# Adaptive-norm block: differential attention, mLSTM, gated merge and feed-forward

A Trainium2 kernel in Tile, and a series of changes to it. Each change is traced through the code, then its result is given.

The kernel splits the fp32 operands of its main matmuls into a high and a low part and sums three products in PSUM; large projections run as `Group` objects of seven products, `p1` to `p7`. `weave` interleaves a list of main steps with a list of filler steps, so code order mixes projections, the sixteen `ada` conditioning units, gate units and the mLSTM and attention cores. Each `ada` unit has a `gather`, which accumulates a tile `ac` on the vector engine, and a `total`, which reduces it by matmul and stores into `gt_d` or `shf`. SBUF and PSUM tiles share a few slots per tag and take them in code order, while intermediate results pass through DRAM tiles such as `sga_d`, `mv_d` and `gt_d`. Semaphores are generated from the recorded accesses to each tile.

## The inputs

The reference program's inputs, by name, type and shape:

~~~text
x: float32 [1, 1024, 1024]
c: float32 [1, 1024]
w_ada: float32 [1, 1024, 6144]
b_ada: float32 [1, 6144]
norm_mix_g: float32 [1, 1024]
norm_ffn_g: float32 [1, 1024]
w_in: float32 [1, 1024, 9224]
b_igate: float32 [1, 4]
b_fgate: float32 [1, 4]
qn_g: float32 [1, 64]
kn_g: float32 [1, 64]
lam_qk: float32 [1, 4, 64]
subln_g: float32 [1, 128]
rel_table: float32 [32, 8]
conv_w: float32 [1, 4, 2048]
conv_b: float32 [1, 2048]
mhn_g: float32 [1, 256]
w_a: float32 [1, 1024, 1024]
w_m: float32 [1, 1024, 1024]
w_out: float32 [1, 1024, 1024]
w_ff1: float32 [1, 1024, 4096]
w_ff2: float32 [1, 4096, 1024]
~~~

## The kernel

This version passes the check below. Parts that the changes do not touch are left out, as marked.

~~~python
import math
from contextlib import ExitStack
import concourse.bass as bass
import concourse.tile as tile
from concourse import mybir
from concourse._compat import with_exitstack
F32 = mybir.dt.float32
F32R = mybir.dt.float32r
BF16 = mybir.dt.bfloat16
AF = mybir.ActivationFunctionType
ALU = mybir.AluOpType
AX = mybir.AxisListType
PSUM = bass.MemoryType.PSUM
DRAM = bass.MemoryType.DRAM
P = 128
S = 1024
D = 1024
NT = S // P
KT = D // P
AH = 8
MH = 4
DFF = 4096
EPS = 1e-6
NEG = -1.0e30
LAM_INIT = 0.8 - 0.6 * math.exp(-0.3 * 0)
C_AQ, C_AK, C_AV = 0, 1024, 2048
C_MQ, C_MK, C_MV, C_MO = 3072, 4096, 5120, 6144
C_MG = 7168
C_GA, C_GM = 7176, 8200
# ... lines 30 to 37 left out
):
# ... lines 39 to 41 left out
    cp = ctx.enter_context(tc.tile_pool(name="cp", bufs=1))
    dp = ctx.enter_context(tc.tile_pool(name="dp", bufs=1, space=DRAM))
    wp = ctx.enter_context(tc.tile_pool(name="wp", bufs=2))
    xp = ctx.enter_context(tc.tile_pool(name="xp", bufs=4))
    sp = ctx.enter_context(tc.tile_pool(name="sp", bufs=1))
    pp = ctx.enter_context(tc.tile_pool(name="pp", bufs=1, space=PSUM))
    BUFS = {"v": 4, "r": 8, "e": 4, "u": 2, "b": 2, "f": 5, "m": 4}
    def wt(tag, shape, name, dt=F32):
        return sp.tile(shape, dt, name=name, tag=tag, bufs=BUFS[tag])
    def bank(tag, name):
        return pp.tile([P, 512], F32, name=name, tag=tag, bufs={"mm": 2, "pa": 3, "pb": 3}[tag])
    ya_d = dp.tile([D, S], F32, name="ya_d")
    ym_d = dp.tile([D, S], F32, name="ym_d")
    sga_d = dp.tile([D, S], F32, name="sga_d")
    sgm_d = dp.tile([D, S], F32, name="sgm_d")
    mb_d = dp.tile([D, S], F32, name="mb_d")
    mq_d = dp.tile([2 * D, S], F32, name="mq_d")
    mv_d = dp.tile([S, D], F32, name="mv_d")
    mo_d = dp.tile([S, D], F32, name="mo_d")
    av_d = dp.tile([S, D], F32, name="av_d")
    gs_d = dp.tile([16, S], F32, name="gs_d")
    xn_d = dp.tile([S, D], F32, name="xn_d")
    gt_d = dp.tile([2, P, D], F32, name="gt_d")
    ub_d = dp.tile([AH, S + P], F32, name="ub_d")
    ea_d = dp.tile([32, S], F32, name="ea_d")
    ksq = cp.tile([P, 3, P], F32, name="ksq")
# ... lines 68 to 72 left out
    class Params:
        def __init__(self, name, n):
            self.n, self.r = n, 0
            self.rows = wt("u", [n, P], name + "r")
            self.cols = cp.tile([P, n], F32, name=name)
        def add(self, src, n):
            r = self.r
            pin(nc.sync.dma_start(self.rows[r:r + n, 0:src.shape[-1]], src))
            self.r += n
            return self.cols[:, r:r + n]
        def turn(self):
            tp = bank("pb", "tp")
            nc.tensor.transpose(tp[:, 0:self.n], self.rows, ident[0:self.n, 0:self.n])
            nc.vector.tensor_copy(self.cols, tp[:, 0:self.n])
    def row(v):
        return v.rearrange("o (k p) -> (o k) p", p=P)
# ... lines 89 to 92 left out
    nhalf = cp.tile([P, 16], F32, name="nhalf")
    nc.vector.memset(nhalf, -0.5)
    cond = cp.tile([P, KT], F32, name="cond")
    shf = cp.tile([P, 2, KT], F32, name="shf")
    gsf = cp.tile([P, KT], F32, name="gsf")
    nlam = cp.tile([P, 1], F32, name="nlam")
    cold = cp.tile([P, NT, MH], F32, name="cold")
    colo = cp.tile([P, NT, MH], F32, name="colo")
    emn = cp.tile([P, NT, MH], F32, name="emn")
    wk = cp.tile([P, 3, 2, MH], F32, name="wk")
    at = cp.tile([P, 3, 2, MH], F32, name="at")
    dec = cp.tile([P, 2, MH], F32, name="dec")
    turn = [0]
    def split_lo(dst, src, hi, pool=None):
        if pool is None:
            turn[0] += 1
            pool = turn[0] % 2
        return (nc.gpsimd if pool else nc.vector).tensor_tensor(dst, src, hi.bitcast(F32), op=ALU.subtract)
    def load_w(parts, n, pool=None, factor=None):
        hi = wp.tile([P, 2048], F32R, name="w_hi", tag="wh")
        lo = wp.tile([P, 2048], F32R, name="w_lo", tag="wl")
        for q, (src, sel) in enumerate(parts):
            st = wp.tile([P, 1024], F32, name="w_st", tag="ws", bufs=2)
# ... lines 116 to 124 left out
    def rows_of(n):
        return [(lambda v, q=q: v[:, q * n // 2:(q + 1) * n // 2, :]) for q in range(2)]
    def load_cols(w, c0, pool=None, factor=None):
        src = w[:, c0:c0 + 256].rearrange("(k p) c -> p k c", p=P)
        return load_w([(f(src), f) for f in rows_of(KT)], KT, pool, factor)
    def mm3(o, ah, al, bh, bl, first, last):
        nc.tensor.matmul(o, lhsT=ah, rhs=bh, start=first, stop=False)
        nc.tensor.matmul(o, lhsT=ah, rhs=bl, start=False, stop=False)
        nc.tensor.matmul(o, lhsT=al, rhs=bh, start=False, stop=last)
    class ActX:
        def __init__(self, name):
            self.t = [[xp.tile([P, 4, S], F32R, name=f"{name}{r}{i}", tag="x") for i in range(2)] for r in range(2)]
        def at(self, k, t0, n):
            return tuple(self.t[r][k // 4][:, k % 4, t0:t0 + n] for r in range(2))
    class ActY:
        def __init__(self, name):
            self.h = [wt("r", [P, S], f"{name}h{k}", F32R) for k in range(8)]
            self.l = [wt("v" if k < 4 else "e", [P, S], f"{name}l{k}", F32R) for k in range(8)]
        def at(self, k, t0, n):
            return self.h[k][:, t0:t0 + n], self.l[k][:, t0:t0 + n]
    plan = []
    def ahead():
        if plan and not callable(plan[0]):
            return
        if plan:
            plan[0] = (plan[0](),)
    def next_w(more=True):
        ahead()
        w = plan.pop(0)[0]
        if more:
            ahead()
        return w
    def proj_tok(a, w, o, j):
        for k in range(KT):
            ah, al = a.at(k, j * P, P)
            mm3(o, ah, al, w[0][:, k, :], w[1][:, k, :], k == 0, k == KT - 1)
    def proj_feat(a, w, o, c0, t0, n=512):
        for k in range(KT):
            bh, bl = a.at(k, t0, n)
            mm3(o, w[0][:, k, c0:c0 + P], w[1][:, k, c0:c0 + P], bh, bl, k == 0, k == KT - 1)
    def feat_steps(a, get_w, c0, t0, tag, out):
        box = []
        def step(q):
            if not q:
                box.append(bank(tag, "ps"))
            w = get_w()
            for k in range(q * KT // 2, (q + 1) * KT // 2):
                bh, bl = a.at(k, t0, 512)
                mm3(box[0], w[0][:, k, c0:c0 + P], w[1][:, k, c0:c0 + P], bh, bl, k == 0, k == KT - 1)
            if q == 2 - 1:
                out(box[0])
        return [lambda q=q: step(q) for q in range(2)]
    def tok_steps(a, get_w, j, tag, out):
# ... lines 178 to 187 left out
        return [lambda t=t, q=q: step(t, q) for t in range(2) for q in range(1)]
    def once(load):
        box = []
        def get():
            if not box:
                box.append(load())
            return box[0]
        return get
    def rsqrt(dst, src, n, scale):
        nc.vector.tensor_scalar(dst, src, scale, EPS, op0=ALU.mult, op1=ALU.add)
        nc.gpsimd.tensor_tensor(dst, dst, nhalf[:, 0:n], op=ALU.pow)
    def rsqrt_newton(dst, src, n, scale):
        nt = cp.tile([P, 2, 16], F32, name="nt", tag="nt", bufs=2)
# ... lines 201 to 207 left out
    def run(steps):
        for f in steps:
            f()
    def weave(main, filler):
        done = 0
        for i, f in enumerate(main):
            f()
            want = (i + 1) * len(filler) // len(main)
            run(filler[done:want])
            done = want
    load = [0.0, 0.0]
    def busy(n):
        load[0] += n
    def passed(n):
        load[:] = [max(0.0, v - n) for v in load]
    def pick(pool=None, n=1):
        if pool is None:
            pool = load[1] + 3 * n < load[0] + n
        load[int(pool)] += 3 * n if pool else n
        return pool
    def sub(o, a, b, pool=None, n=1):
        (nc.gpsimd if pick(pool, n) else nc.vector).tensor_tensor(o, a, b, op=ALU.subtract)
    def add(o, a, b, pool=None, n=1):
        (nc.gpsimd if pick(pool, n) else nc.vector).tensor_tensor(o, a, b, op=ALU.add)
    def parts(dst, src, pool=None, n=1):
        nc.scalar.activation(dst[0], src, AF.Copy)
        split_lo(dst[1], src, dst[0], pick(pool, n))
# ... lines 235 to 243 left out
    def ws_tile():
        return wp.tile([P, 1024], F32, name="w_st", tag="ws", bufs=2)
    def w_tile():
        wturn[0] += 1
        return wp.tile([P, 2048], F32R, name="w_op", tag="wh" if wturn[0] % 2 else "wl")
    B = {}
    class Group:
        def __init__(self, w, cs, n, raw, m7="m"):
            self.w, self.cs, self.n, self.raw, self.a, self.m7_tag = w, cs, n, raw, {}, m7
            self.ns = range(n // P)
            self.m1, self.m7, self.pa, self.pb, self.pc = {}, {}, {}, {}, {}
# ... lines 255 to 270 left out
        def operand(self, i, t, src):
            parts((t[:, 0], t[:, 1]), src, *self.pool, n=self.n // P)
            self.a[i] = lambda k: (t[:, 0, k, :], t[:, 1, k, :])
        pool = (None, True,)[1:]
        def load(self):
            st, n, (c0, c1) = [], self.n, self.cs
            for q in range(2):
# ... lines 278 to 312 left out
        def s3(self):
            return wt("f", [P, 4, P], "s3")
        def p1(self):
            for n in self.ns:
                self.pa[n] = bank("mm", "pa1")
                self.m1[n] = wt("m", [P, 512], "m1")
                self.prod(1, n, self.pa[n], True)
                nc.scalar.activation(self.m1[n], self.pa[n], AF.Copy)
        def p2(self):
            for n in self.ns:
                self.prod(2, n, self.pa[n], False)
                self.out(0, 0, n, self.pa[n], None, None)
# ... lines 325 to 330 left out
        def p5(self):
            for n in self.ns:
                self.pb[n] = bank("pa", "pb5")
                self.prod(5, n, self.pb[n], True)
                add(self.m7[n], self.pb[n], self.m7[n], False)
# ... lines 336 to 341 left out
        def p3(self):
            for n in self.ns:
                self.prod(3, n, self.pb[n], False)
                self.out(0, 1, n, self.pb[n], self.m1[n], None)
        def p4(self):
            for n in self.ns:
                self.prod(4, n, self.pc[n], False)
                self.out(1, 0, n, self.pc[n], self.m1[n], self.m1[n])
        def all(self, filler=()):
            self.load()
            self.weights((1, 7, 2, 5, 6, 3, 4))
            weave([self.p1, self.p7, self.p2, self.p5, self.p6, self.p3, self.p4], filler)
    hT = ActX("hT")
    th = cp.tile([P, KT], F32, name="th")
# ... lines 356 to 358 left out
    ssx = cp.tile([P, NT], F32, name="ssx")
    shg = cp.tile([P, 2, KT], F32, name="shg")
    gsc = cp.tile([P, KT], F32, name="gsc")
# ... lines 362 to 364 left out
    def x_square(j):
        xt = xs[j] = wt("v", [P, D], "xt")
        nc.sync.dma_start(xt, x2[j * P:(j + 1) * P, :])
        jk = wt("f", [P, D], "jk", BF16)
        pin(nc.scalar.activation(jk, xt, AF.Square, accum_out=ssx[:, j:j + 1]))
    def x_rms(j):
        v = ssx[:, j:j + 1]
        pin(nc.vector.tensor_scalar(v, v, 1.0 / D, EPS, op0=ALU.mult, op1=ALU.add))
        pin(nc.gpsimd.tensor_tensor(v, v, nhalf[:, 0:1], op=ALU.pow))
    def x_turn(j):
        xt = xs.pop(j)
        pin(nc.vector.tensor_scalar(xt, xt, ssx[:, j:j + 1], None, op0=ALU.mult))
        tps[j] = [bank("pa" if q else "pb", "tp") for q in range(2)]
        for k in range(KT):
            nc.tensor.transpose(tps[j][k // 4][:, (k % 4) * P:(k % 4 + 1) * P], xt[:, k * P:(k + 1) * P], ident)
    def x_out(j):
        for q, tp in enumerate(tps.pop(j)):
            pin((nc.vector.tensor_copy if q else nc.scalar.copy)(
                xT[q][j // 2][:, :, (j % 2) * P:(j % 2 + 1) * P], tp.rearrange("p (k t) -> p k t", k=4)
            ))
    def load_mod(q, j):
# ... lines 386 to 393 left out
        else:
# ... lines 395 to 400 left out
            pin(nc.scalar.activation(wa[:, 1, :], wa[:, 1, :], AF.Copy, scale=cond[:, j:j + 1]))
            pin(nc.gpsimd.tensor_tensor(a[:, 1, :], wa[:, 1, :], a[:, 1, :], op=ALU.add))
    def modulate(q):
        ks = slice(q * 4, q * 4 + 4)
        mod = bank("pa", "mod")
        for s in range(8):
            nc.tensor.matmul(
                mod[:, 2 * s:2 * s + 2], lhsT=mods[q][:, s // 4, (s % 4) * P:(s % 4 + 1) * P], rhs=ones[:, 0:2],
                start=True, stop=True,
            )
        nc.vector.tensor_tensor(
# ... lines 412 to 433 left out
    gb = cp.tile([P, 8], F32, name="gb")
    def first_unit(wgs):
# ... lines 436 to 438 left out
        def half(q, js=range(NT)):
            ks = range(q * 4, q * 4 + 4)
            for j in js:
                o = ops[j // 2][:, (j % 2) * 256:(j % 2) * 256 + 256]
                for k in ks:
                    a = hT.at(k, j * P, P)
                    for ra, rb in ((0, 0), (0, 1), (1, 0)):
                        nc.tensor.matmul(
                            o, lhsT=a[ra], rhs=w[rb][:, k, :], start=k == 0 and ra == rb and j % 2 == 0,
                            stop=k == KT - 1 and ra == 1, skip_group_check=True,
                        )
                if q and j % 2:
                    out_gate(ops[j // 2], 0, j // 2)
                if j % 4 == 3:
                    for k in ks:
                        b = hT.at(k, (j // 4) * 512, 512)
                        nc.tensor.matmul(
                            gps[j // 4][0:16, :], lhsT=wgs[:, k, :], rhs=b[0], start=k == 0, stop=False,
                            skip_group_check=True,
                        )
                        nc.tensor.matmul(
                            gps[j // 4][0:8, :], lhsT=wgs[:, k, 0:8], rhs=b[1], start=False, stop=k == KT - 1,
                            skip_group_check=True,
                        )
        return half, gps
    def out_gate(ps, h, g, into=None):
        mo = wt("m", [P, 512], "mo") if into is None else into
        nc.scalar.activation(mo, ps, AF.Tanh, scale=0.5)
        nc.vector.tensor_scalar(mo, mo, 0.5, 0.5, op0=ALU.mult, op1=ALU.add)
        busy(1)
        nc.sync.dma_start(tok_rows(mo_d, h * 256, g), mo.rearrange("p (t c) -> p t c", t=2))
    def tok_rows(d, c0, g):
        return d[g * 256:(g + 1) * 256, c0:c0 + 256].rearrange("(t p) c -> p t c", p=P)
    def gate_rows(gps):
        gs = wt("b", [16, S], "gs")
        for i in range(2):
            nc.scalar.copy(gs[:, i * 512:(i + 1) * 512], gps[i][0:16, :])
        nc.sync.dma_start(gs_d, gs)
    def ml_gates():
        z = wt("f", [P, NT, 8], "z")
        gs = wt("b", [16, S], "gs")
        nc.sync.dma_start(gs, gs_d)
        yield
        tp = bank("pa", "tp")
        for t in range(NT):
# ... lines 484 to 488 left out
        lcol = cp.tile([P, NT, MH], F32, name="lcol")
        nc.scalar.activation(lcol, zf, AF.Abs)
        nc.scalar.activation(lcol, lcol, AF.Exp, scale=-1.0)
        nc.scalar.activation(lcol, lcol, AF.Ln, bias=ones[:, 0:1])
        nc.vector.scalar_tensor_tensor(lcol, zf, 0.0, lcol, op0=ALU.min, op1=ALU.subtract)
        nc.vector.tensor_copy(cold, z[:, :, 0:4])
        rep = wt("f", [P, NT, 2, 8, MH], "rep")
        for r, v in enumerate((lcol, cold)):
            nc.vector.tensor_copy(rep[:, :, r, :, :], v.unsqueeze(2).to_broadcast([P, NT, 8, MH]))
        lf = wt("v", [32, S], "lf")
        zi = wt("v", [32, S], "zi")
        mt = wt("v", [32, S], "mt")
        yield
        for q in range(2):
            tp = bank("pb", "tp")
            for t in range(4):
                nc.tensor.transpose(
                    tp[0:64, t * P:(t + 1) * P], rep[:, q * 4 + t, :, :, :].rearrange("p r i h -> p (r i h)"), ident
                )
            nc.vector.tensor_copy(lf[:, q * 512:(q + 1) * 512], tp[0:32, :])
            nc.scalar.copy(zi[:, q * 512:(q + 1) * 512], tp[32:64, :])
        nc.vector.tensor_tensor_scan(mt, lf, zi, 0.0, op0=ALU.add, op1=ALU.max)
        k0 = wt("e", [32, S], "k0")
        k1 = wt("e", [32, S], "k1")
        nc.sync.dma_start(k0, k_rows[0])
        nc.sync.dma_start(k1, k_rows[1])
        zf = wt("v", [32, S], "zf")
        nc.vector.tensor_tensor(zf, lf, k0, op=ALU.mult)
        nc.vector.tensor_tensor_scan(zf, k1, zf, 0.0, op0=ALU.mult, op1=ALU.add)
        nc.vector.tensor_tensor(zf, zf, mt, op=ALU.subtract)
        nc.sync.dma_start(ea_d, zf)
        yield
        tp = bank("pb", "tp")
        for t in range(NT):
            nc.tensor.transpose(tp[:, t * 32:(t + 1) * 32], mt[:, t * P:(t + 1) * P], ident[0:32, 0:32])
        mcol = wt("f", [P, NT, MH], "mcol")
        nc.vector.tensor_copy(mcol, tp[:, 0:256].rearrange("p (t r) -> p t r", r=32)[:, :, 0:4])
        nc.vector.tensor_scalar(emn, mcol, -1.0, 88.0, op0=ALU.mult, op1=ALU.min)
        nc.scalar.activation(emn, emn, AF.Exp)
        lps = bank("pb", "lps")
        flat = lambda t: t.rearrange("p t h -> p (t h)")
        for q, (m, v) in enumerate(((tri_le, lcol), (ones, lcol), (end_row, mcol))):
            nc.tensor.matmul(lps[:, q * 32:(q + 1) * 32], lhsT=m, rhs=flat(v), start=True, stop=True)
        ll = wt("f", [P, 3, NT, MH], "ll")
        nc.vector.tensor_copy(ll.rearrange("p q t h -> p (q t h)"), lps[:, 0:96])
        cs, tot, end = ll[:, 0], ll[:, 1], ll[:, 2]
# ... lines 535 to 539 left out
            nc.vector.tensor_tensor(at[:, :, b, :], at[:, :, b, :], end[:, 1:7:2, :], op=ALU.add)
        nc.vector.tensor_tensor(wk[:, :, 0, :], wk[:, :, 0, :], tot[:, 1:7:2, :], op=ALU.add)
        nc.vector.tensor_tensor(at[:, :, 1, :], at[:, :, 1, :], tot[:, 2:8:2, :], op=ALU.add)
        nc.vector.tensor_tensor(dec, tot[:, 2:6:2, :], tot[:, 3:7:2, :], op=ALU.add)
        nc.vector.tensor_tensor(dec, dec, end[:, 1:5:2, :], op=ALU.add)
        nc.vector.tensor_tensor(dec, dec, end[:, 3:7:2, :], op=ALU.subtract)
        for v in (wk, at, dec):
            nc.scalar.activation(v, v, AF.Exp)
    def ada_unit(u):
        c0 = 2048 + u * 256
        box = []
        def gather():
            ac = wt("f", [P, 256], "ac")
            box.append(ac)
            src = w_ada[0][:, c0:c0 + 256].rearrange("(k p) c -> p k c", p=P)
            for q in range(2):
                stv = cr[1].rearrange("p (k c) -> p k c", k=4)
                nc.sync.dma_start(stv, src[:, q * 4:q * 4 + 4, :])
                for k in range(4):
                    kk = q * 4 + k
                    if kk == 0:
                        nc.vector.tensor_scalar(ac, stv[:, k, :], cond[:, 0:1], None, op0=ALU.mult)
                    else:
                        nc.vector.scalar_tensor_tensor(
                            ac, stv[:, k, :], cond[:, kk:kk + 1], ac, op0=ALU.mult, op1=ALU.add
                        )
        def total():
            ac = box[0]
            ps = bank("pa", "adp")
            if u < 4 or u >= 12:
                nc.tensor.matmul(ps[:, 0:256], lhsT=ones, rhs=ac, start=True, stop=True)
                br = wt("f", [P, 256], "br")
                nc.sync.dma_start(br, bass.AP(tensor=b_ada.tensor, offset=b_ada.offset + c0, ap=[[0, P], [1, 256]]))
                nc.vector.tensor_tensor(br, ps[:, 0:256], br, op=ALU.add)
                i, cc = (0, u * 256) if u < 4 else (1, (u - 12) * 256)
                nc.gpsimd.dma_start(gt_d[i, :, cc:cc + 256], br)
            else:
                for t in range(2):
                    nc.tensor.matmul(
                        ps[:, 2 * t:2 * t + 2], lhsT=ac[:, t * P:(t + 1) * P], rhs=ones[:, 0:2], start=True, stop=True
                    )
                s0 = (u - 4) * 2
                nc.vector.tensor_tensor(
                    shf.rearrange("p s k -> p (s k)")[:, s0:s0 + 2], ps[:, 0:4:2],
                    bada[:, 3:5, :].rearrange("p s k -> p (s k)")[:, s0:s0 + 2], op=ALU.add,
                )
        return gather, total
    def gate_unit(i):
        dst = (sga_d, sgm_d)[i // 4]
        f = (i % 4) * 256
        get_w = once(next_w)
        def out(ps, t, t0):
            sg = wt("f", [P, 512], "sg")
            nc.scalar.copy(sg, ps)
            nc.sync.dma_start(dst[f + t * P:f + (t + 1) * P, t0:t0 + 512], sg)
        return sum((
            feat_steps(hT, get_w, t * P, t0, "mm", lambda ps, t=t, t0=t0: out(ps, t, t0))
            for t in range(2) for t0 in (0, 512)
        ), [])
    class Conv(Group):
        def __init__(self, i, h):
            c0 = (C_MQ, C_MK)[i] + h * 256
            super().__init__(w_in[0], (c0, c0 + P), P, ws_tile)
            self.i, self.ch = i, i * 8 + h * 2
        pool = (None, True,)[1:]
        def out(self, t, hf, n, a, b, into):
            c = crow[t][:, hf * 512:hf * 512 + 512]
            if b is None:
                nc.scalar.activation(c, a, AF.Copy)
            else:
                add(c, a, b, None if (t, hf) == (1, 1) else False)
            if (t, hf) in ((0, 1), (1, 0)):
                self.conv(t)
        def conv(self, t):
            ch, u = self.ch + t, crow[t]
            scl = (0.5, 0.5 / 16.0)[self.i]
            ac = wt("b", [P, S], "cv")
            nc.scalar.activation(ac, u, AF.Identity, bias=cvb[:, ch:ch + 1], scale=cvw[:, 3, ch:ch + 1])
            for s in range(1, 4):
                nc.vector.scalar_tensor_tensor(
                    ac[:, s:S], u[:, 0:S - s], cvw[:, 3 - s, ch:ch + 1], ac[:, s:S], op0=ALU.mult, op1=ALU.add
                )
            nc.scalar.activation(u, ac, AF.Tanh, scale=0.5 / scl)
            nc.vector.scalar_tensor_tensor(ac, u, 1.0, ac, op0=ALU.add, op1=ALU.mult)
            busy(8)
            nc.sync.dma_start(mq_d[ch * P:(ch + 1) * P, :], ac)
    class Tok(Group):
        def __init__(self, *what):
            cols = {"v": C_MV, "o": C_MO, "a": C_AV}
            self.what, self.n_raw = what, 0
            super().__init__(w_in[0], [cols[w] + h * 256 for w, h in what], 2 * P, self.raw_tile)
        pool = (None,)[1:]
        def raw_tile(self):
            self.n_raw += 1
            return ws_tile() if self.n_raw < 3 else wt("b", [P, 1024], "w_st")
        def s3(self):
            return cr[0].rearrange("p (k c) -> p k c", k=4)
        def out(self, t, hf, n, a, b, into):
            (kind, h), g = self.what[t], hf * 2 + n
            c = into
            if b is not None:
                if c is None:
                    c = wt("f", [P, 512], "c")
                add(c, a, b, None if (t, hf) == (1, 1) else False)
            if kind == "o":
                if c is None:
                    c = wt("f", [P, 512], "c")
                    out_gate(a, h, g, c)
                else:
                    out_gate(c, h, g, c)
                return
            if c is None:
                c = wt("f", [P, 512], "c")
                nc.scalar.activation(c, a, AF.Copy)
            nc.sync.dma_start(tok_rows(mv_d if kind == "v" else av_d, h * 256, g), c.rearrange("p (t c) -> p t c", t=2))
    def ml_in(h, hd):
        def half(hf):
            if hf == 0:
                hd.update(qk={}, kc=[wt("b", [P, S], "kc") for _ in range(2)], v=[], o=[])
                for t in range(2):
                    nc.sync.dma_start(hd["kc"][t], mq_d[D + (h * 2 + t) * P:D + (h * 2 + t + 1) * P, :])
            ts_ = slice(hf * 512, hf * 512 + 512)
            q = wt("u", [P, 2, 512], "qr")
            nc.sync.dma_start(q, mq_d[h * 256:(h + 1) * 256, ts_].rearrange("(t p) s -> p t s", p=P))
            for i in (1, 0):
                for t in range(2):
                    d = hd["qk"][i, t, hf] = wt("r", [P, 2, 512], "qk", F32R)
                    parts((d[:, 0, :], d[:, 1, :]), hd["kc"][t][:, ts_] if i else q[:, t, :])
        def vals(g):
            if g % 2 == 0:
                hd["vr"] = wt("u", [P, 2, 2, 256], "vr")
                nc.sync.dma_start(
                    hd["vr"], mv_d[g * 256:(g + 2) * 256, h * 256:(h + 1) * 256].rearrange("(g t p) c -> p g t c", p=P, t=2)
                )
            vr = hd["vr"][:, g % 2]
            vt = wt("v", [P, 2, 2, 258], "vt", F32R)
            parts((vt[:, :, 0, 0:256], vt[:, :, 1, 0:256]), vr)
            nc.gpsimd.memset(vt[:, :, 0, 256:258].bitcast(F32), 1.0)
            nc.gpsimd.memset(vt[:, :, 1, 256:258].bitcast(F32), 0.0)
            hd["v"].append(vt)
            mo = wt("m", [P, 2, 256], "mo")
            nc.sync.dma_start(mo, tok_rows(mo_d, h * 256, g))
            hd["o"].append(mo)
        return half, vals
    def ml_core(h, hd, more):
        state = {}
        def pre(g):
# ... lines 687 to 695 left out
            for b in range(2):
                blk = ex[:, b, b * P:(b + 1) * P]
                nc.gpsimd.affine_select(
                    blk, blk, pattern=[[1, P]], compare_op=ALU.is_ge, fill=NEG, base=0, channel_multiplier=-1
                )
                nc.scalar.activation(blk, blk, AF.Exp, bias=cold[:, 2 * g + b, h:h + 1])
            nc.scalar.activation(ex[:, 0, P:256], ex[:, 0, P:256], AF.Exp, bias=colo[:, 2 * g, h:h + 1])
            nc.gpsimd.memset(ex[:, 1, 0:P], 0.0)
        def weights(g):
            ex = state.pop(("ex", g))
            st = bank("pa", "st")
            tg = slice(g % 2 * 256, g % 2 * 256 + 256)
            for b in range(2):
                ss = slice((g % 2 * 2 + b) * P, (g % 2 * 2 + b + 1) * P)
                for k in range(2):
                    q, kk = hd["qk"][0, k, g // 2], hd["qk"][1, k, g // 2]
                    mm3(st[:, b * 256:(b + 1) * 256], kk[:, 0, ss], kk[:, 1, ss], q[:, 0, tg], q[:, 1, tg], k == 0, k == 1)
            exf = ex.rearrange("p b t -> p (b t)")
            nc.vector.tensor_tensor(exf, st, exf, op=ALU.mult)
            sw = wt("e", [P, 2, 512], "sw", F32R)
            nc.scalar.activation(sw[:, 0, :], exf, AF.Copy)
# ... lines 717 to 776 left out
        def norm(g):
# ... lines 778 to 780 left out
            ssh = cp.tile([P, 2], F32, name="ssh", tag="ssh", bufs=2)
            for tt in range(2):
# ... lines 783 to 787 left out
                dn = cp.tile([P, 1], F32, name="dn", tag="dn", bufs=2)
# ... lines 789 to 814 left out
        def step(f, g):
            return lambda: f(g)
# ... lines 817 to 826 left out
    def at_start():
# ... lines 828 to 833 left out
        lsum = cp.tile([P, 2], F32, name="lsum")
# ... lines 835 to 839 left out
        relt = cp.tile([32, AH], F32, name="relt")
# ... lines 841 to 852 left out
    def at_qk(h, hd):
        get_w = once(next_w)
        hd["raw"] = {}
        def out(ps, hf, jj):
            if jj == 0:
                hd["raw"][hf] = wt("u", [P, 4, 256], "raw")
            nc.scalar.copy(hd["raw"][hf][:, jj * 2:jj * 2 + 2, :], ps.rearrange("p (t c) -> p t c", t=2))
        return sum((
            tok_steps(hT, get_w, hf * 4 + jj * 2, "mm", lambda ps, hf=hf, jj=jj: out(ps, hf, jj))
            for hf in range(2) for jj in range(2)
        ), [])
# ... lines 864 to 885 left out
    def at_prep(h, hd):
        hd["q"] = {}
        def norm(hf):
# ... lines 889 to 897 left out
            rr = cp.tile([P, 16], F32, name="rr", tag="rr", bufs=2)
# ... lines 899 to 927 left out
    def at_core(h, hd, vts):
        state = {}
        def soft(qi):
            hf, q4 = qi // 4, qi % 4
            n = (qi + 1) * P
            mneg = cp.tile([P, 4], F32, name="mneg", tag="mneg", bufs=3)
            ssum = cp.tile([P, 4], F32, name="ssum", tag="ssum", bufs=3)
# ... lines 935 to 980 left out
        def sums(qi):
            hf, q4 = qi // 4, qi % 4
            if q4 == 0:
                state["y", hf] = (wt("m", [P, 4, P], "yt"), cp.tile([P, 4], F32, name="ssy", tag="ssy", bufs=2))
# ... lines 985 to 1022 left out
    def reload(a, src, pool=None):
        def step(t0, k):
            st = wp.tile([P, 2, 512], F32, name="w_st", tag="ws", bufs=2)
# ... lines 1026 to 1030 left out
        return [lambda t0=t0, k=k: step(t0, k) for t0 in (0, 512) for k in range(0, KT, 2)]
    def gated(src, f0, t0):
        sg = wt("f", [P, 512], "sg")
        nc.sync.dma_start(sg, src[f0:f0 + P, t0:t0 + 512])
        nc.scalar.activation(sg, sg, AF.Tanh, scale=0.5)
        def out(ps):
            nc.vector.scalar_tensor_tensor(sg, sg, 1.0, ps, op0=ALU.add, op1=ALU.mult)
            return sg
        return out
    def m_unit(ym, u):
        get_w = once(next_w)
        def part(t, t0):
            f0 = u * 256 + t * P
            box = []
# ... lines 1045 to 1048 left out
            def start():
                box.append(gated(sgm_d, f0, t0))
                steps[0]()
            return [start] + steps[1:]
        return sum((part(t, t0) for t0 in (0, 512) for t in range(2)), [])
    def cols(c0, pool=None):
        plan.append(lambda: load_cols(w_in[0], c0, pool))
    def gate_cols(i):
        cols((C_GA, C_GM)[i // 4] + (i % 4) * 256, True)
    def qk_cols(h):
        srcs = [
            w_in[0][:, c0 + h * P:c0 + (h + 1) * P].rearrange("(k p) c -> p k c", p=P) for c0 in (C_AQ, C_AK)
        ]
        plan.append(lambda: load_w([(srcs[q], lambda v, q=q: v[:, :, q * P:(q + 1) * P]) for q in range(2)], KT, True))
    AT_GATES = {2: 5, 4: 6, 6: 7}
# ... lines 1064 to 1067 left out
    for h in range(AH):
        if h % 2 == 0 and h // 2 not in (0,):
            cols(C_AV + h * P, True)
        if h + 1 < AH:
            qk_cols(h + 1)
        if h in AT_GATES:
            gate_cols(AT_GATES[h])
    for u in range(4):
        plan.append(lambda u=u: load_cols(w_m[0], u * 256, True))
    ada = [ada_unit(u) for u in range(16)]
    for j in range(NT + 3):
        if j < NT:
# ... lines 1080 to 1088 left out
        if j == 2:
# ... lines 1090 to 1101 left out
            nc.vector.tensor_tensor(wgs[:, :, 8:16], wg, wgs[:, :, 0:8].bitcast(F32), op=ALU.subtract)
            for i, g in enumerate((b_igate, b_fgate)):
                pin(nc.sync.dma_start(
                    gb[:, 4 * i:4 * i + 4], bass.AP(tensor=g.tensor, offset=g.offset, ap=[[0, P], [1, 4]])
# ... lines 1106 to 1148 left out
    right(4, "rruu")
    cr = [wt("r", [P, S], "crow") for _ in range(2)]
    crow = cr
    toks = ((("v", 0), ("v", 1)), (("v", 2), ("v", 3)), (("o", 1), ("o", 2)), (("o", 3), ("a", 0)))
    extra = [[] for _ in range(7 * len(toks))]
    na = 0
    while na < 16 and na * 2 + 6 < len(extra):
        extra[na * 2].append(ada[na][0])
        extra[na * 2 + 6].append(ada[na][1])
        na += 1
    extra = [lambda v=v: run(v) for v in extra]
    for q, what in enumerate(toks):
        Tok(*what).all(extra[q * 7:q * 7 + 7])
    for h in range(MH):
        for i in range(2):
            Conv(i, h).all()
    ahead()
    qg = cp.tile([P, 2], F32, name="qg")
    for i, g in enumerate((qn_g, kn_g)):
        for hf in range(2):
            nc.sync.dma_start(qg[hf * 64:(hf + 1) * 64, i:i + 1], g.rearrange("o d -> d o"))
    late = []
    heads = [dict() for _ in range(AH)]
    mls = [dict() for _ in range(MH)]
    mg = ml_gates()
    units = sum((gate_unit(i) for i in range(1)), [])
    for i in range(len(units)):
        if i in (0, 3, 6):
            next(mg, None)
        units[i]()
    for _ in mg:
        pass
    first, vals = ml_in(0, mls[0])
    first(0)
    vals(0)
    vals(1)
    for h in range(MH):
        first(1)
        vals(2)
        vals(3)
        nxt = ml_in(h + 1, mls[h + 1]) if h < MH - 1 else None
        core, nlate = ml_core(h, mls[h], nxt)
        filler = late + gate_unit(h + 1)
        more = ada[na + h::MH]
        for u, (gather, total) in enumerate(more):
            filler.insert(len(filler) * (2 * u + 1) // (2 * len(more) + 1), gather)
            filler.insert(len(filler) * (2 * u + 2) // (2 * len(more) + 1), total)
        if h == MH - 1:
            filler += [at_start] + at_qk(0, heads[0])
        weave(core, filler)
        late = nlate
        if nxt:
            first, vals = nxt
    vts = []
    run(at_v(0, vts) + late + at_prep(0, heads[0]))
    late = []
    for h in range(AH):
        core, nlate = at_core(h, heads[h], vts)
        filler = list(late)
        if h + 1 < AH:
            filler += at_qk(h + 1, heads[h + 1])
            if h in AT_GATES:
                filler += gate_unit(AT_GATES[h])
            filler += at_prep(h + 1, heads[h + 1])
        else:
            ym = ActX("ym")
            units = sum((m_unit(ym, u) for u in range(4)), [])
            filler += reload(ym, ym_d, True) + units[0:12 * 2]
        weave(core, filler)
        late = nlate
        if h % 2 and h + 1 < AH:
            vts = []
            run(at_v(h + 1, vts))
    class Chunks:
        def __init__(self, xs):
            self.n, self.jobs, self.made, self.tmp = 0, [], 0, {}
            us = [wt(t, [P, 2, 512], "s_op", F32R) for t in ("u", "u", "b", "b")]
            self.s = [
                lambda k: (us[k][:, 0, :], us[k][:, 1, :]), lambda k: (xs[:, k, 0, :], xs[:, k, 1, :]),
            ]
            self.t = [self.t_set() for _ in range(2)]
            self.sets = 0
        def t_set(self):
            ts = [
                wp.tile([P, 2048], F32R, name="t_op", tag=t).rearrange("p (k r c) -> p k r c", k=2, r=2)
# ... lines 1234 to 1236 left out
        def add(self, order, left, right, out):
            self.jobs += [(i, order, left, right, out) for i in order]
        def prep(self):
            n = self.made
            if n >= len(self.jobs):
                return
            self.made += 1
# ... lines 1244 to 1290 left out
        def run(self):
            i, order, _, _, out = self.jobs[self.n]
            s, t = self.s[self.n % 2], self.t[self.n % 2]
            self.n += 1
            if i in (1, 5, 6, 7):
                tags = ("pb", "pb", "pb", "pa") if self.sets % 2 else ("mm", "mm", "pa", "pa")
                self.sets += 1
                bs = [bank(b, "cps") for b in tags]
                if i != 6:
                    setattr(self, {1: "p2", 5: "p3", 7: "p4"}[i], bs)
            else:
                bs = getattr(self, f"p{i}")
            for j in range(4):
                mm_block(bs[j], lambda k: tuple(v[:, j * P:(j + 1) * P] for v in s(k)), t, i in (1, 5, 6, 7))
                out(i, j, bs[j])
                passed(4.3)
    ORDER_X = (1, 7, 2, 4, 5, 6, 3)
    ORDER_Y = (1, 2, 5, 6, 3, 7, 4)
    def quad(t):
        return lambda k: (t[k][:, 0:512], t[4 + k][:, 0:512], t[k][:, 512:1024], t[4 + k][:, 512:1024])
    def quad_r(t):
        return lambda k: (t[k][:, 0:512], t[k][:, 512:1024], t[4 + k][:, 0:512], t[4 + k][:, 512:1024])
    def fetch(tag, name, src, ks, then=None):
# ... lines 1314 to 1319 left out
            ts.append(t)
        return ts
    run(late)
    raw_l = [wt("r", [P, D], "wa") for _ in range(8)]
    raw_r = [wt("v" if k // 4 else "e", [P, S], "yar") for k in range(8)]
    for k in range(8):
        nc.sync.dma_start(raw_l[k], w_a[0][k * P:(k + 1) * P, :])
        nc.sync.dma_start(raw_r[k], ya_d[k * P:(k + 1) * P, :])
    rest = units[12 * 2:]
    run(rest[0:4])
    mgs = [xp.tile([P, 2, 4, 512], F32, name=f"mg{n}", tag="x") for n in range(3)]
    (m11, m21), (m12, m22), (u1, u2) = ((t[:, 0], t[:, 1]) for t in mgs)
    load[:] = [0.0, 0.0]
    ch = Chunks(xp.tile([P, 4, 2, 512], F32R, name="s_op", tag="x"))
    gta = wp.tile([P, D], F32, name="gta", tag="ws", bufs=2)
    nc.sync.dma_start(gta, gt_d[0])
    nc.vector.tensor_scalar(gta, gta, 0.5, None, op0=ALU.mult)
    def behind(t):
        nc.vector.tensor_tensor(t, t, gta, op=ALU.mult)
        busy(2)
    def merge(dst, c, f0, t0):
        mb = wt("m", [P, 512], "mb")
        nc.sync.dma_start(mb, mb_d[f0:f0 + P, t0:t0 + 512])
        sg = gated(sga_d, f0, t0)(c)
        busy(1)
        add(dst, sg, mb)
    def out_a(i, j, ps):
        f0, f1 = j * P, 512 + j * P
# ... lines 1348 to 1370 left out
    for n in range(7):
# ... lines 1372 to 1375 left out
        if n == 5:
            wo += fetch("v", "wo", w_out[0], range(4, 8), behind)
            xr = fetch("r", "xr", x2, range(8))
            ssq = cp.tile([P, NT, 2], F32, name="ssq")
            ssf = cp.tile([P, NT], F32, name="ssf")
            def square(j, hf):
                jk = wt("f", [P, 512], "jk", BF16)
                nc.scalar.activation(jk, xr[j][:, hf * 512:hf * 512 + 512], AF.Square, accum_out=ssq[:, j, hf:hf + 1])
# ... lines 1384 to 1424 left out
    NG = DFF // 256
    act_d = dp.tile([DFF, S], F32, name="act_d")
    def norm_feat(js, act, dst):
        def feat(k):
            tp = bank("pb", "tp")
            for t, j in enumerate(js):
                nc.tensor.transpose(tp[:, t * P:(t + 1) * P], xr[j][:, k * P:(k + 1) * P], ident)
            g, b = gsf[:, k:k + 1], shf[:, 0, k:k + 1]
            if k in act:
                nc.scalar.activation(dst(k), tp, AF.Identity, bias=b, scale=g)
            else:
                nc.vector.tensor_scalar(dst(k), tp, g, b, op0=ALU.mult, op1=ALU.add)
                busy(1.2)
        return [lambda k=k: feat(k) for k in range(KT)]
    class Ff1(Group):
        def __init__(self, g):
            super().__init__(
                w_ff1[0], (g * 256, g * 256 + P), P,
                lambda: wt("u", [P, 1024], "w_st") if g % 2 else ws_tile(), "b" if g < 4 else "m",
            )
            self.g = g
        def out(self, t, hf, n, a, b, into):
            c = into
            if c is None:
                c = wt("f", [P, 512], "c")
            if b is None:
                nc.scalar.activation(c, a, AF.Relu)
                nc.vector.tensor_tensor(c, a, c, op=ALU.mult)
            else:
                add(c, a, b, None if (t, hf) == (1, 1) else False)
                nc.vector.scalar_tensor_tensor(c, c, 0.0, c, op0=ALU.max, op1=ALU.mult)
            busy(1)
            r0 = self.g * 256 + t * P
            nc.sync.dma_start(act_d[r0:r0 + P, hf * 512:hf * 512 + 512], c)
    eb = [wt("e", [P, 2, 512], f"eb{k}") for k in range(4)]
    e_at = lambda k: eb[k // 2][:, k % 2, :]
    def b_tile(i, tag, n):
        if tag == "x":
            t = xp.tile([P, 2, 4, 512], F32R, name=f"b{n}", tag="x")
# ... lines 1464 to 1470 left out
    def half0(k):
        feat0[k]()
        parts(B[1 + k // 4](k % 4), e_at(k))
# ... lines 1474 to 1503 left out
    def feats(k):
        feat1[k]()
        feat1[4 + k]()
        right(7, k)
    def left(g, order, load=False):
        if load:
            g.load()
        g.weights(order)
# ... lines 1512 to 1548 left out
    NC = DFF // 1024
    acc = [xp.tile([P, 2, 4, 512], F32, name=f"acc{n}", tag="x") for n in range(3)]
# ... lines 1551 to 1553 left out
    gtf = wp.tile([P, D], F32, name="gtf", tag="ws", bufs=2)
# ... lines 1555 to 1570 left out
    ch = Chunks(xp.tile([P, 4, 2, 512], F32R, name="s_op", tag="x"))
# ... lines 1572 to 1591 left out
_INS = [
# ... lines 1593 to 1595 left out
_OUTS = [((1, S, D), "float32")]
# ... lines 1597 to 1611 left out
def kernel(**inputs):
# ... lines 1613 to 1620 left out
    for name, a in {**given, **_constants()}.items():
        arrays[f"in_{name}_dram"] = a
        args.append(nc.dram_tensor(f"in_{name}_dram", a.shape, _mybir.dt.from_np(a.dtype), kind="ExternalInput").ap())
    for i, (shape, dtype) in enumerate(_OUTS):
        dt = _mybir.dt.from_np(_np.dtype(dtype))
        args.append(nc.dram_tensor(f"out_{i}_dram", shape, dt, kind="ExternalOutput").ap())
# ... lines 1627 to 1632 left out
~~~

## The check

Each version is built for the chip and then run in the instruction-level simulator with its race detector on. The run must end, and the outputs must be finite and agree with the reference within bounds. A version can fail by a data race (a PSUM bank conflict among them), a semaphore race, a deadlock, NaN or inf, wrong values, a read of memory that it has not written, or a refusal by the build. The simulator fills memory that was never written with NaN and refuses most reads of bytes that still belong to an earlier tile. Tile gives a tile its slot at its first write; tiles of one tag take their slots in the order in which the code first writes them, while other ready work may be reordered; a deadlock over slots is found when the kernel is built.

## Change 1, to the kernel above

~~~diff
--- before.py
+++ after.py
@@ -1189,10 +1189,10 @@
         nxt = ml_in(h + 1, mls[h + 1]) if h < MH - 1 else None
         core, nlate = ml_core(h, mls[h], nxt)
         filler = late + gate_unit(h + 1)
-        more = ada[na + h::MH]
-        for u, (gather, total) in enumerate(more):
-            filler.insert(len(filler) * (2 * u + 1) // (2 * len(more) + 1), gather)
-            filler.insert(len(filler) * (2 * u + 2) // (2 * len(more) + 1), total)
+        if na + h < 16:
+            n = len(filler)
+            filler.insert(n // 3, ada[na + h][0])
+            filler.insert(n * 2 // 3, ada[na + h][1])
         if h == MH - 1:
             filler += [at_start] + at_qk(0, heads[0])
         weave(core, filler)
~~~

The change replaces the strided slice `more`, which hands leftover `ada` units to the `ml_core` fillers, with at most one unit per head, inserted at a third and two thirds of `filler`. Two things are to be checked: whether every `ada` unit from `na` to 15 still runs, so that all of `gt_d` is written before it is read, and whether each `total` follows its `gather` with the "f" slots sufficing.

`toks` has four entries, so `extra` has 28 places, and `while na < 16 and na * 2 + 6 < len(extra)` leaves `na` at 11. Units 0 to 10 run among the `Tok` products and five units, 11 to 15, remain. The new lines add `ada[na + h]` once per head for `h` from 0 to 3, which gives units 11, 12, 13 and 14. Unit 15 is never called. Its `total` has `i, cc` equal to (1, 768), so columns 768 to 1023 of `gt_d[1]` do not get their store.

Each filler holds at least the eight steps of `gate_unit(h + 1)`, so `n // 3` is smaller than `n * 2 // 3` and each `total` follows its `gather`. A head adds one `ac` to a tag of five slots. This place holds.

`gta` loads `gt_d[0]`, which units 0 to 3 fill completely. The second [P, D] tile, `gtf`, is for `gt_d[1]`, and a quarter of that half is memory never written, which the simulator has filled with NaN.

Verdict: it produces NaN or inf.

Result: the version produced NaN or inf.

~~~text
NonfiniteError: gt_d_83 has 32768 nan elements, 25%
~~~

## Change 2, to the kernel above

~~~diff
--- before.py
+++ after.py
@@ -549,11 +549,12 @@
         c0 = 2048 + u * 256
         box = []
         def gather():
-            ac = wt("f", [P, 256], "ac")
+            ac = cp.tile([P, 256], F32, name="ac", tag="ac", bufs=1)
             box.append(ac)
             src = w_ada[0][:, c0:c0 + 256].rearrange("(k p) c -> p k c", p=P)
             for q in range(2):
-                stv = cr[1].rearrange("p (k c) -> p k c", k=4)
+                st = wp.tile([P, 1024], F32, name="w_st", tag="ws", bufs=2)
+                stv = st.rearrange("p (k c) -> p k c", k=4)
                 nc.sync.dma_start(stv, src[:, q * 4:q * 4 + 4, :])
                 for k in range(4):
                     kk = q * 4 + k
@@ -591,7 +592,7 @@
         def out(ps, t, t0):
             sg = wt("f", [P, 512], "sg")
             nc.scalar.copy(sg, ps)
-            nc.sync.dma_start(dst[f + t * P:f + (t + 1) * P, t0:t0 + 512], sg)
+            nc.gpsimd.dma_start(dst[f + t * P:f + (t + 1) * P, t0:t0 + 512], sg)
         return sum((
             feat_steps(hT, get_w, t * P, t0, "mm", lambda ps, t=t, t0=t0: out(ps, t, t0))
             for t in range(2) for t0 in (0, 512)
~~~

The change moves `gather`'s accumulator to a one-slot "ac" tag and its staging from `cr[1]` to "ws" tiles, and issues `gate_unit`'s stores from `nc.gpsimd`. Two things are to be checked: whether the "ac" and "ws" slots can be released in the first-write order set by `gather`, `total` and the `Tok` loads, and whether the stores to `sga_d` and `sgm_d` land before `gated` reads them.

Each `Tok` runs seven products with one entry of `extra` after each. Unit u has its `gather` at `extra[2u]` and its `total` at `extra[2u + 6]`, while tag "ac" has one slot. Unit 3 gathers in `extra[6]`, at the end of the first `Tok`. Its two staging tiles fill both "ws" slots and are released only after they are read into its `ac`, which waits for unit 2's `ac`.

Unit 2's `ac` is released by the matmul of its `total`, in `extra[10]`, after `p5` of the second `Tok`. That matmul first writes a "pa" bank, which must follow the two `pb5` banks. Product 5 needs the second `Tok`'s weights, and `raw_tile` puts the first two raw tiles in "ws", behind unit 3's staging. So unit 3 waits for unit 2's `total`, that for `pb5`, `pb5` for "ws", and "ws" for unit 3.

The stores hold: `sga_d` and `sgm_d` are tracked tiles, so the load in `gated` waits for their completion whichever queue issued them. The circle of slots stops the build.

Verdict: it deadlocks.

Result: the version deadlocked.

~~~text
DeadlockException: Deadlock detected!
Tile k0_3906 (needed by I-3908, InstDMACopy from kernel.py::513) is waiting for a slot of tag 'e' of pool 'sp' (bufs=4); all of that tag's slots are held by t5_603, t5_604, t5_605, t5_606.
Tile w_st_1714 (needed by I-1716, InstDMACopy from kernel.py::289) is waiting for a slot of tag 'b' of pool 'sp' (bufs=2); all of that tag's slots are held by w_st_1248, w_st_1249.
Tile ac_1231 (needed by I-1234, InstTensorScalarPtr from kernel.py::562) is waiting for a slot of tag 'ac' (without tag= or offset=, a tile's tag is its name) of pool 'cp' (bufs=1); all of that tag's slots are held by ac_1106.
Tile w_st_1244 (needed by I-1246, InstDMACopy from kernel.py::289) is waiting for a slot of tag 'ws' of pool 'wp' (bufs=2); all of that tag's slots are held by w_st_1232, w_st_1238.
[cut]
~~~

## Change 3, to the kernel above

~~~diff
--- before.py
+++ after.py
@@ -1183,18 +1183,18 @@
     vals(0)
     vals(1)
     for h in range(MH):
+        a = ada[4 * h:4 * h + 4]
         first(1)
         vals(2)
         vals(3)
         nxt = ml_in(h + 1, mls[h + 1]) if h < MH - 1 else None
         core, nlate = ml_core(h, mls[h], nxt)
-        filler = late + gate_unit(h + 1)
-        more = ada[na + h::MH]
-        for u, (gather, total) in enumerate(more):
-            filler.insert(len(filler) * (2 * u + 1) // (2 * len(more) + 1), gather)
-            filler.insert(len(filler) * (2 * u + 2) // (2 * len(more) + 1), total)
+        filler = late + gate_unit(h)
         if h == MH - 1:
             filler += [at_start] + at_qk(0, heads[0])
+        for u in range(4):
+            filler.insert((2 * u + 1) * len(filler) // 8, a[u][0])
+            filler.insert((2 * u + 2) * len(filler) // 8, a[u][1])
         weave(core, filler)
         late = nlate
         if nxt:
@@ -1329,7 +1329,6 @@
     run(rest[0:4])
     mgs = [xp.tile([P, 2, 4, 512], F32, name=f"mg{n}", tag="x") for n in range(3)]
     (m11, m21), (m12, m22), (u1, u2) = ((t[:, 0], t[:, 1]) for t in mgs)
-    load[:] = [0.0, 0.0]
     ch = Chunks(xp.tile([P, 4, 2, 512], F32R, name="s_op", tag="x"))
     gta = wp.tile([P, D], F32, name="gta", tag="ws", bufs=2)
     nc.sync.dma_start(gta, gt_d[0])
~~~

The change gives each `ml_core` head four `ada` units counted from zero, pairs head `h` with `gate_unit(h)`, and drops the `load` reset before the first `Chunks`. Two things are to be checked: whether the `gate_unit` calls match the weights queued in `plan` and fill all of `sga_d` and `sgm_d`, and whether each `total` reads through `box[0]` an `ac` that is still valid.

`dst = (sga_d, sgm_d)[i // 4]` makes unit 4 the writer of the first 256 rows of `sgm_d`. The calls are now unit 0 before the loop, 0 to 3 inside it, and 5, 6, 7 from `AT_GATES`. Unit 0 runs twice and unit 4 never, so those rows stay unwritten. That fault shows only when `gated` loads them; the build comes first.

The `extra` loop still runs units 0 to 10, and `ada[4 * h:4 * h + 4]` runs them again. The second `total` reads `box[0]`, the first `ac`, which therefore stays live into `ml_core`. Gathers 0 to 4 fill all five "f" slots, the last after `p7` of the second `Tok`. Its `p2` then needs an "f" tile `c`.

Unit 0's second `total` needs a "pa" bank, coded after that `Tok`'s two `pb5` and unit 2's `adp`, three slots. `p3` empties `pb5` into an "f" `c`, and `adp` drains into an "f" `br`, both coded behind the waiting `c`. No `ac` is ever released.

Verdict: it deadlocks.

Result: the version deadlocked.

~~~text
DeadlockException: Deadlock detected!
Tile k0_3884 (needed by I-3886, InstDMACopy from kernel.py::513) is waiting for a slot of tag 'e' of pool 'sp' (bufs=4); all of that tag's slots are held by t5_603, t5_604, t5_605, t5_606.
Tile w_st_2179 (needed by I-2181, InstDMACopy from kernel.py::289) is waiting for a slot of tag 'ws' of pool 'wp' (bufs=2); all of that tag's slots are held by w_st_1696, w_st_1697.
Tile c_1418 (needed by I-1419, InstActivation from kernel.py::653) is waiting for a slot of tag 'f' of pool 'sp' (bufs=5); all of that tag's slots are held by ac_1102, ac_1225, ac_1383, ac_864, ac_983.
Tile w_st_2183 (needed by I-2185, InstDMACopy from kernel.py::289) is waiting for a slot of tag 'b' of pool 'sp' (bufs=2); all of that tag's slots are held by w_st_1700, w_st_1701.
[cut]
~~~

## Change 4, to the kernel above

~~~diff
--- before.py
+++ after.py
@@ -498,7 +498,6 @@
         lf = wt("v", [32, S], "lf")
         zi = wt("v", [32, S], "zi")
         mt = wt("v", [32, S], "mt")
-        yield
         for q in range(2):
             tp = bank("pb", "tp")
             for t in range(4):
@@ -517,7 +516,6 @@
         nc.vector.tensor_tensor_scan(zf, k1, zf, 0.0, op0=ALU.mult, op1=ALU.add)
         nc.vector.tensor_tensor(zf, zf, mt, op=ALU.subtract)
         nc.sync.dma_start(ea_d, zf)
-        yield
         tp = bank("pb", "tp")
         for t in range(NT):
             nc.tensor.transpose(tp[:, t * 32:(t + 1) * 32], mt[:, t * P:(t + 1) * P], ident[0:32, 0:32])
~~~

The change removes two of the `yield` statements in `ml_gates`, so its middle and last parts run in one resumption between the `gate_unit` steps. Two things are to be checked: whether the remaining `next(mg, None)` calls and the draining loop still run all of `ml_gates` before `ml_core` uses its results, and whether the "f" and "pb" slots suffice in the new first-write order.

`gate_unit(0)` gives eight steps, and `next(mg, None)` comes before steps 0, 3 and 6. With the `yield` after the load of `gs` left, the first call stops there, the second runs to the end, the third gets the default `None`, and `for _ in mg` finds nothing. The writes of `cold`, `emn`, `wk`, `at` and `dec` are all traced before `ml_core` is entered, and the tracked accesses make its reads wait for them.

The second resumption now writes `z`, `rep`, `mcol` and `ll` in "f" without an `sg` between them. They are four tiles for five slots, so none needs another's release. The remaining slot serves `sg`, which its own store frees, and the `ac` tiles of the `Tok` phase have their `total` earlier in the code.

`gate_unit` uses "mm" banks, so the "pb" order stays two `tp`, a third `tp`, then `lps`. With three slots, `lps` takes the first one, freed by the copies into `lf` and `zi`. Those two, `mt` and the second `zf` are four tiles for four "v" slots.

Verdict: it passes the check.

Result: the version passed the check.

## Change 5, to the kernel above

~~~diff
--- before.py
+++ after.py
@@ -1189,10 +1189,10 @@
         nxt = ml_in(h + 1, mls[h + 1]) if h < MH - 1 else None
         core, nlate = ml_core(h, mls[h], nxt)
         filler = late + gate_unit(h + 1)
-        more = ada[na + h::MH]
-        for u, (gather, total) in enumerate(more):
-            filler.insert(len(filler) * (2 * u + 1) // (2 * len(more) + 1), gather)
-            filler.insert(len(filler) * (2 * u + 2) // (2 * len(more) + 1), total)
+        if na + h < 16 and h < 2:
+            n = len(filler)
+            filler.insert(n // 3, ada[na + h][0])
+            filler.insert(n * 2 // 3, ada[na + h][1])
         if h == MH - 1:
             filler += [at_start] + at_qk(0, heads[0])
         weave(core, filler)
@@ -1329,7 +1329,6 @@
     run(rest[0:4])
     mgs = [xp.tile([P, 2, 4, 512], F32, name=f"mg{n}", tag="x") for n in range(3)]
     (m11, m21), (m12, m22), (u1, u2) = ((t[:, 0], t[:, 1]) for t in mgs)
-    load[:] = [0.0, 0.0]
     ch = Chunks(xp.tile([P, 4, 2, 512], F32R, name="s_op", tag="x"))
     gta = wp.tile([P, D], F32, name="gta", tag="ws", bufs=2)
     nc.sync.dma_start(gta, gt_d[0])
~~~

The change inserts one leftover `ada` unit into the filler of each of the first two `ml_core` heads only, and drops the `load` reset before the first `Chunks`. Two things are to be checked: whether every column of `gt_d` is written before it is loaded, and whether `pick`, starting from the carried-over `load`, sends to `nc.gpsimd` only operations whose operands lie in SBUF.

`extra` has 28 places, so the `while` loop leaves `na` at 11 and units 11 to 15 remain. The condition `na + h < 16 and h < 2` places unit 11 in head 0 and unit 12 in head 1, and heads 2 and 3 add none. `total` stores units 12 to 15 at `cc = (u - 12) * 256` of `gt_d[1]`. Only unit 12 runs, which covers columns 0 to 255. Units 13, 14 and 15 never store, so columns 256 to 1023 on all 128 partitions stay unwritten.

`pick` compares `load[1] + 3 * n < load[0] + n` and its result chooses an engine, so a carried-over `load` shifts the balance and no data. The printed calls of `add` that read a bank fix the engine, as in `add(self.m7[n], self.pb[n], self.m7[n], False)`. `merge` leaves the choice open and adds `sg` and `mb`, both tiles of `sp`. This place holds.

`gta` loads the complete `gt_d[0]`. The same-shaped `gtf` is for `gt_d[1]`, three quarters of which is still the simulator's NaN fill.

Verdict: it produces NaN or inf.

Result: the version produced NaN or inf.

~~~text
NonfiniteError: gt_d_83 has 98304 nan elements, 75%
~~~
